# A change to a kernel

A Trainium2 kernel in raw Bass. Each change is traced through the code before it is run; then its result is given, and at the end why.

## The inputs

From the reference program:

~~~python
D_MODEL = 1024
BATCH = 1
SEQ = 128
DEPTH = 1
DEC_BATCH = 1
DEC_SEQ = 512
PAST_LEN = 128
GRID_W = 64
N_HEADS = 8
N_KV_HEADS = 2
GROUP = N_HEADS // N_KV_HEADS
HEAD_DIM = 64
ATTN_WIDTH = N_HEADS * HEAD_DIM
KV_WIDTH = N_KV_HEADS * HEAD_DIM
WINDOW = 128
BLOCK = 128
ROPE_THETA = 10000.0
AXIS_DIM = HEAD_DIM // 2
AXIS_FREQS = AXIS_DIM // 2
CONV_CH = D_MODEL - ATTN_WIDTH
CONV_K = 31
CONV_PAD = CONV_K // 2
IN_WIDTH = ATTN_WIDTH + 2 * KV_WIDTH + 2 * CONV_CH
MIX_WIDTH = ATTN_WIDTH + CONV_CH
N_KEYS = 128
N_EXPERTS = N_KEYS * N_KEYS
PEER_HEADS = 8
PEER_QDIM = 256
PEER_HALF = PEER_QDIM // 2
PEER_TOPK = 16
PEER_TOKEN_BLOCK = 128
EPS = 1e-6
kernel_name = "hybrid_dit_swa_conformer_peer_step"
_drawn_inputs = setup_inputs
def setup_inputs(seed: int = 0) -> dict:
    key = jax.random.key(seed)
    ks = jax.random.split(key, 24)
    f = jnp.float32
    n = lambda k, shape, s: jax.random.normal(k, shape, f) * s
    return {
        "x_prompt": n(ks[0], (BATCH, SEQ, D_MODEL), 1.0),
        "x_sample": n(ks[1], (DEC_BATCH, DEC_SEQ, D_MODEL), 1.0),
        "cache_k": n(ks[2], (DEC_BATCH, DEPTH, PAST_LEN, N_KV_HEADS, HEAD_DIM), 1.0),
        "cache_v": n(ks[3], (DEC_BATCH, DEPTH, PAST_LEN, N_KV_HEADS, HEAD_DIM), 1.0),
        "c": n(ks[4], (DEC_BATCH, D_MODEL), 1.0),
        "c_ctx": n(ks[5], (D_MODEL,), 1.0),
        "norm1": 1.0 + n(ks[6], (DEPTH, D_MODEL), 0.01),
        "norm2": 1.0 + n(ks[7], (DEPTH, D_MODEL), 0.01),
        "w_ada": n(ks[8], (DEPTH, D_MODEL, 6 * D_MODEL), 0.5 * D_MODEL ** -0.5),
        "b_ada": n(ks[9], (DEPTH, 6 * D_MODEL), 0.02),
        "w_in": n(ks[10], (DEPTH, D_MODEL, IN_WIDTH), D_MODEL ** -0.5),
        "w_out": n(ks[11], (DEPTH, MIX_WIDTH, D_MODEL), MIX_WIDTH ** -0.5),
        "q_norm": 1.0 + n(ks[12], (DEPTH, HEAD_DIM), 0.01),
        "k_norm": 1.0 + n(ks[13], (DEPTH, HEAD_DIM), 0.01),
        "attn_sink": n(ks[14], (DEPTH, N_HEADS), 0.5),
        "conv_dw": n(ks[15], (DEPTH, CONV_K, CONV_CH), CONV_K ** -0.5),
        "conv_dw_b": n(ks[16], (DEPTH, CONV_CH), 0.02),
        "conv_ln_g": 1.0 + n(ks[17], (DEPTH, CONV_CH), 0.01),
        "conv_ln_b": n(ks[18], (DEPTH, CONV_CH), 0.02),
        "conv_pw": n(ks[19], (DEPTH, CONV_CH, CONV_CH), CONV_CH ** -0.5),
        "peer_wq": n(ks[20], (DEPTH, D_MODEL, PEER_HEADS * PEER_QDIM), D_MODEL ** -0.5),
        "peer_keys": n(ks[21], (DEPTH, PEER_HEADS, 2, N_KEYS, PEER_HALF), PEER_HALF ** -0.5),
        "peer_u": n(ks[22], (DEPTH, N_EXPERTS, D_MODEL), D_MODEL ** -0.5),
        "peer_v": n(ks[23], (DEPTH, N_EXPERTS, D_MODEL), 1.0),
    }
def setup_inputs(seed=0):
    import zlib
    import numpy as np
    out = dict(_drawn_inputs(seed))
    spreads = {}
    factors = {'cache_k': 3.197,
     'cache_v': 11.356,
     'norm1': 5.718,
     'norm2': 11.131,
     'q_norm': 8.0,
     'k_norm': 5.518,
     'attn_sink': 8.0,
     'conv_dw_b': 4.348,
     'conv_ln_g': 36.58,
     'conv_ln_b': 17.754}
    for name, (base, spread) in spreads.items():
        noise = np.random.default_rng([zlib.crc32(name.encode()), seed]).standard_normal(out[name].shape)
        drawn = base * np.exp(spread * noise) if base else spread * noise
        out[name] = __import__('jax').numpy.asarray(drawn.astype(out[name].dtype))
    for name, factor in factors.items():
        out[name] = (out[name] * factor).astype(out[name].dtype)
    return out
~~~

## The kernel

This version passes the check below. Parts that the changes do not touch are left out, as marked.

~~~python
from contextlib import ExitStack
import concourse.bass as bass
from concourse import mybir
F32 = mybir.dt.float32
F32R = mybir.dt.float32r
BF16 = mybir.dt.bfloat16
U32 = mybir.dt.uint32
ACT = mybir.ActivationFunctionType
ALU = mybir.AluOpType
AX_X = mybir.AxisListType.X
P = 128
D = 1024
DC = D // P
T_L, T_P = 512, 128
N = T_L + T_P
TILES = N // P
TP = TILES - 1
ORDER = (4, 3, 2, 1, 0)
N_GATHER = 2
N_DENSE = TILES - N_GATHER
# ... lines 21 to 28 left out
PH = 8
SB = 2 * PH
TOP = 16
SLOTS = PH * TOP
KEYS = 128
# ... lines 34 to 43 left out
def rank_ranges():
# ... lines 45 to 47 left out
    assert sorted(at) == list(range(CAND)) and all((r <= EARLY) == (k < N_EARLY) for k, r in enumerate(rank))
# ... lines 49 to 57 left out
QK_BLOCK = [b for b, (kind, _) in enumerate(IN_KINDS) if kind in "kq"]
# ... lines 59 to 67 left out
C_ID, C_SEL, C_ROT, C_MASK, C_IOTA, C_SUM, C_COS, C_SIN, C_AT = 0, 128, 130, 258, 898, 1026, 1028, 1540, 2052
C_END = C_AT + CAND
COLS = 32
M_SH1, M_SC1, M_G1, M_SH2, M_SC2, M_G2 = (8 * i for i in range(6))
GSTEPS = SLOTS // 16
# ... lines 73 to 75 left out
N_SUMMED = TILES - N_GATHER
GR = 4
GB = 16
JB = 8
STEPS = KEYS // JB
# ... lines 81 to 86 stand in the diff
        if t == TP:
            spans, m0 = [(0, True, TP, 1)], 2
        elif t == 0:
            spans, m0 = [(0, True, 0, 2), (2, False, 0, 1)], 2
        elif t == T_L // P - 1:
# ... lines 92 to 94 left out
        units.append((t, pair, spans, m0, sum(s[3] for s in spans)))
    return units
UNITS = attention_units()
# ... lines 98 to 100 left out
def build(nc, x_in, wblk, vecs, consts, kctx, vctx, keys, table, ublk, vtab, y_out, o_k, o_v):
    ctx = ExitStack()
    with ctx:
        def sb(name, shape, dt=F32):
            return ctx.enter_context(nc.sbuf_tensor(name, shape, dt))
        def sem(name):
            return ctx.enter_context(nc.semaphore(name))
# ... lines 108 to 111 left out
        mod = sb("mod", [P, 48, 2])
# ... lines 113 to 115 left out
        idxu = sb("idxu", [P, TILES, SLOTS], U32)
        gw = sb("gw", [P, TILES, SLOTS])
        ef = sb("ef", [P, TILES, SLOTS])
        h2tok = sb("h2tok", [P, N_GATHER, D])
# ... lines 120 to 131 left out
        def view(c0, *shape):
            n = 1
            for k in shape:
                n *= k
            flat = slab[:, c0:c0 + n]
            names = "abcd"[:len(shape)]
            if len(shape) == 1:
                return flat
            return flat.rearrange(f"p ({' '.join(names)}) -> p {' '.join(names)}", **dict(zip(names, shape)))
# ... lines 141 to 173 left out
        last_early, last_late = view(35712, N_GATHER, N_EARLY, EARLY), view(36032, N_GATHER, CAND, EARLY)
        half_last_early, half_last_late = view(37312, N_GATHER, EARLY, N_EARLY // 2), view(37472, N_GATHER, EARLY, CAND // 2)
        ex = view(18608, TILES, PH, TOP)
        count = view(19248, CAND * EARLY // 2).bitcast(BF16).rearrange("p (n k) -> p n k", n=CAND)
        accs = (view(9216, 2, D), view(23552, 2, D))
        e1u, e2u = (view(33792 + n, ND).bitcast(U32) for n in (0, ND))
        gnT, away = view(34560, ND), view(34944, 4, KEYS)
        hot_a, hot_b = view(15360, 4, 4, P), view(17408, 4, 4, P)
        gbuf = view(19456, 2, KEYS, TG)
        uraw, vraw = view(5120, 2, 2, DC, P), view(19456, 2, 2, D)
# ... lines 184 to 189 stand in the diff
        whi, uhi, vhi = split("whi", 0, [P, 2, ND]), split("uhi", 768, [P, 2, DC, P]), split("vhi", 3072, [P, 2, D])
        ulo, vlo, wlo = split("ulo", 5120, [P, 4, DC, P]), split("vlo", 19456, [P, 4, D]), split("wlo", 36864, [P, 4, ND])
        mhi, mlo = split("mhi", 19824, [P, DC, N]), split("mlo", 11904, [P, DC, N])
        ohi, olo = split("ohi", 24944, [P, 2, DC, P]), split("olo", 36352, [P, 2, DC, P])
        hhi, hlo = split("hhi", 27648, [P, DC, ND]), split("hlo", 30720, [P, DC, ND])
        g_dram = nc.dram_tensor("g_dram", [KEYS // QUAD, P, NG, QUAD * TG], F32).ap()
        psum = ctx.enter_context(nc.psum_tensor("psum", [P, 8, 512], F32))
        def bank(b, n=1):
            return psum[:, b:b + n, :].rearrange("p a n -> p (a n)")
        ld_vec = sem("ld_vec"); ld_x = sem("ld_x"); ld_con = sem("ld_con"); ld_sel = sem("ld_sel"); ld_key = sem("ld_key"); cond_zero = sem("cond_zero"); ones_set = sem("ones_set"); cond_set = sem("cond_set")
        mod_set = sem("mod_set"); row_copied = sem("row_copied"); ada_tp = sem("ada_tp"); blk_done = sem("blk_done")
        squares = sem("squares"); sums = sem("sums"); sums_read = sem("sums_read"); inverse = sem("inverse"); root = sem("root"); piled = sem("piled")
        scaled = sem("scaled"); h_ready = sem("h_ready"); lin_act = sem("lin_act"); lin_dve = sem("lin_dve"); spread = sem("spread")
        znorm = sem("znorm"); rd_set = sem("rd_set"); root_summed = sem("root_summed"); root_inverse = sem("root_inverse"); rooted = sem("rooted"); rot_done = sem("rot_done"); rot_read = sem("rot_read"); qk_ready = sem("qk_ready"); sc_done = sem("sc_done")
        sc_read = sem("sc_read"); mx_ready = sem("mx_ready"); ex_done = sem("ex_done"); p_ready = sem("p_ready"); tp_done = sem("tp_done")
        tp_read = sem("tp_read"); pv_done = sem("pv_done"); attn_ready = sem("attn_ready"); conv_step = sem("conv_step")
        centred = sem("centred"); yscaled = sem("yscaled"); y_ready = sem("y_ready"); sk_done = sem("sk_done"); sk_read = sem("sk_read")
        slot_summed = sem("slot_summed"); less_set = sem("less_set"); exped = sem("exped"); picked = sem("picked"); found = sem("found"); looked = sem("looked")
        ranked = sem("ranked"); folded = sem("folded"); number_step = sem("number_step"); valued = sem("valued"); valued_early = sem("valued_early"); folded_early = sem("folded_early"); h2_tp = sem("h2_tp"); xg_ready = sem("xg_ready"); shift_laid = sem("shift_laid"); q_scaled = sem("q_scaled"); q_shift = sem("q_shift"); mix_hi = sem("mix_hi"); mix_lo = sem("mix_lo"); out_hi = sem("out_hi"); out_lo = sem("out_lo")
        h2_tok = sem("h2_tok"); dve_step = sem("dve_step"); topk_step = sem("topk_step"); paced = sem("paced")
        paced_pool = sem("paced_pool"); by_slot = sem("by_slot"); slot_number = sem("slot_number"); slot_set = sem("slot_set"); tried = sem("tried"); dense_looked = sem("dense_looked"); halves_set = sem("halves_set")
        hot_a_set = sem("hot_a_set"); hot_b_set = sem("hot_b_set"); hot_c_set = sem("hot_c_set"); away_set = sem("away_set")
        g_made = sem("g_made"); g_first = sem("g_first"); g_laid = sem("g_laid"); hsplit = sem("hsplit"); uhi_set = sem("uhi_set"); ulo_set = sem("ulo_set")
# ... lines 213 to 219 stand in the diff
        u_in, v_in, g_in, g_out = ([sem(f"{n}{i}") for i in range(2)] for n in ("u_in", "v_in", "g_in", "g_out"))
        row_in = [sem(f"row_in{i}") for i in range(GR)]
        block = ctx.enter_context(nc.Block())
        def V(col, n=1):
            return vec[:, col:col + n]
        ident = con[:, C_ID:C_ID + P]
        lin, stat = (bank(0, 2), bank(2, 2)), bank(4, 2)
        def g_group(b):
            per = P // TG
            return ORDER[N_GATHER + b // per] * per + b % per
        def token_of(b):
# ... lines 231 to 236 stand in the diff
        def _(sp):
            def load(blk, n):
                def one(j, i=None):
                    at = blk + j
                    src = wblk[at] if i is None else wblk[bass.ds(i * RING + at, 1)].rearrange("a p c n -> (a p) c n")
                    sp.wait_ge(blk_done, at - RING + 1 if i is None else i * RING + (at - RING + 1))
                    sp.dma_start(ring[:, at % RING], src).then_inc(ring_in[at % RING], 16)
                whole = n // RING
                with sp.Fori(0, whole) as i:
# ... lines 246 to 249 left out
            sp.dma_start(vec[:], vecs).then_inc(ld_vec, 16)
            sp.dma_start(lead[0], wblk[0]).then_inc(lead_in[0], 16)
            sp.dma_start(x[:], x_in).then_inc(ld_x, 16)
            sp.dma_start(con[:, 0:C_ROT], consts[:, 0:C_ROT]).then_inc(ld_sel, 16)
            for j in range(1, N_ADA1):
                sp.dma_start(lead[j], wblk[j]).then_inc(lead_in[j], 16)
            for j in range(RING):
                sp.wait_ge(blk_done, j + 1)
                sp.dma_start(ring[:, j], wblk[S_IN + j]).then_inc(ring_in[j], 16)
            for dst, src in ((con[:, C_ROT:], consts[:, C_ROT:]), (kc, kctx), (vc, vctx)):
                sp.dma_start(dst, src).then_inc(ld_con, 16)
            load(S_IN + RING, S_OUT - S_IN - RING)
            sp.dma_start(keyT, keys).then_inc(ld_key, 16)
            load(S_OUT, S_END - S_OUT)
            vv = vtab.rearrange("(i j two) n -> j i (two n)", i=KEYS, two=2)
            def u_pair(b, r):
                sp.dma_start(uraw[:, b].rearrange("p two c n -> p (two c n)"), ublk[r].rearrange("a p n -> (a p) n")).then_inc(u_in[b], 16)
            def v_pair(b, r):
                sp.dma_start(vraw[:, b].rearrange("p two n -> p (two n)"), vv[r].rearrange("a i n -> (a i) n")).then_inc(v_in[b], 16)
            def weights_quad(b, r):
                sp.dma_start(gin[:, b].rearrange("p g m -> p (g m)"), g_dram[r].rearrange("a i g m -> (a i) (g m)")).then_inc(g_in[b], 16)
            def load_quad(q_, odd, last=False):
                sp.wait_ge(act_done, 4 * q_ - 2)
                u_pair(0, bass.ds(2 * q_, 1))
                sp.wait_ge(out_done, 4 * q_ - 2)
                v_pair(0, bass.ds(2 * q_, 1))
                sp.wait_ge(act_done, 4 * q_)
                u_pair(1, bass.ds(2 * q_ + 1, 1))
                if not last:
                    sp.wait_ge(w_set, 4 * q_)
                    weights_quad(1 - odd, bass.ds(q_ + 1, 1))
                sp.wait_ge(out_done, 4 * q_)
                v_pair(1, bass.ds(2 * q_ + 1, 1))
            def group_out(b, q0, q1, done):
                sp.dma_start(g_dram[q0:q1, :, g_group(b), :].rearrange("q i m -> i q m"),
                             gbuf[:, b % 2].rearrange("p k t -> p (k t)").rearrange("p (q m) -> p q m", m=QUAD * TG)[:, q0:q1, :]).then_inc(done, 16)
            quads = KEYS // QUAD
            sp.wait_ge(blk_done, S_END)
            for b in range(2):
                u_pair(b, slice(b, b + 1))
            for b in range(NG - 1):
                sp.wait_ge(g_laid, 8 * (b + 1))
                group_out(b, 0, quads, g_out[b % 2])
            sp.wait_ge(g_laid, ND // 4)
            group_out(NG - 1, 0, 2, g_first)
            sp.wait_ge(g_out[0], 16 * (NG // 2))
            v_pair(0, slice(0, 1))
            sp.wait_ge(g_out[1], 16 * (NG // 2 - 1))
            sp.wait_ge(g_first, 16)
# ... lines 299 to 301 left out
            v_pair(1, slice(1, 2))
            sp.wait_ge(g_out[1], 16 * (NG // 2))
            with sp.Fori(0, (quads - 2) // 2) as i:
                load_quad(2 * i + 1, 1)
                load_quad(2 * i + 2, 0)
# ... lines 307 to 313 stand in the diff
        def _(pe):
            def weights(seq, i=None):
                if seq < N_ADA1:
                    pe.wait_ge(lead_in[seq], 16)
                    return lead[seq]
# ... lines 319 to 321 left out
            def ada(seq, b, j0=0, j1=ADA_G):
                for j in range(j0, j1):
                    w = weights(seq + j - j0)
                    for c in range(DC):
                        at = COLS * (c % 4)
                        last = pe.matmul(psum[at:at + COLS, b, j * P:(j + 1) * P], scond[:, c, :], w[:, c, :], start=(c < 4), stop=(c >= DC - 4))
                    last.then_inc(blk_done, 1)
            def ada_turn(rows_, b, g):
                for j in range(ADA_G):
                    col = 2 * (ADA_G * g + j)
                    last = pe.matmul(psum[:, b, col:col + 2], rows_[:, j * P:(j + 1) * P], con[:, C_SEL:C_SEL + 2], start=True, stop=True)
# ... lines 333 to 380 left out
            def rotate(c, turns):
# ... lines 382 to 385 left out
                pe.matmul(psum[:, 6, :], con[:, C_ROT:C_ROT + P], z[:, c, 0:T_L], start=True, stop=True).then_inc(rot_done, 1)
# ... lines 387 to 434 left out
            def score(un):
                t, pair, spans, _, _ = UNITS[un]
# ... lines 437 to 460 left out
            def values(un):
                t, pair, spans, _, nk = UNITS[un]
# ... lines 463 to 578 left out
            pe.wait_ge(h2_tok, 2 * N_GATHER)
            for k in range(N_DENSE):
# ... lines 581 to 584 left out
                pe.transpose(psum[:, k, P:2 * P], gw[:, N_GATHER + k, :], ident).then_inc(by_slot, 1)
            pe.wait_ge(mod_set, 2 + N_MID)
            early = [(n, c, k) for n in range(2) for c in range(DC) for k in range(3)]
            for b in range(ND // 4):
# ... lines 589 to 596 left out
                if b == ND // 8:
                    pe.wait_ge(slot_set, N_DENSE)
                    pe.wait_ge(hsplit, 2)
                    pe.wait_ge(ulo_set, 2)
                if b >= ND // 8:
                    n, c, k = early[b - ND // 8]
                    w, m = ((uhi[:, n], hhi), (uhi[:, n], hlo), (ulo[:, n], hhi))[k]
                    last = pe.matmul(psum[:, n, 0:ND], w[:, c, :], m[:, c, :], start=(c == 0 and k == 0), stop=(c == DC - 1 and k == 2))
                    if c == DC - 1 and k == 2:
                        last.then_inc(act_done, 1)
            def activations(n, jj):
# ... lines 608 to 612 left out
                for c in range(DC):
                    for w, m in ((uhi[:, b], hhi), (uhi[:, b], hlo), (ulo[:, jj % 4], hhi)):
                        last = pe.matmul(psum[:, b, 0:ND], w[:, c, :], m[:, c, :], start=(m_ == 0), stop=(m_ == 3 * DC - 1))
                        m_ += 1
                last.then_inc(act_done, 1)
            def outputs(n, jj, start, stop):
# ... lines 619 to 621 left out
                for t in range(N_DENSE):
                    part = slice(t * P, (t + 1) * P)
                    for half in range(2):
                        cols = slice(512 * half, 512 * (half + 1))
                        for k, (w, m) in enumerate(((whi[:, b], vhi[:, b]), (whi[:, b], vlo[:, r]), (wlo[:, r], vhi[:, b]))):
                            last = pe.matmul(psum[:, 2 + 2 * t + half, :], w[:, part], m[:, cols], start=start and k == 0, stop=stop and k == 2)
                last.then_inc(out_done, 1)
# ... lines 629 to 631 left out
                    activations(jj, jj)
                if jj:
                    outputs(jj - 1, jj - 1, jj == 1, False)
            with pe.Fori(1, STEPS) as i:
                for jj in range(JB):
                    activations(i * JB + jj, jj)
                    outputs(i * JB + (jj - 1), jj - 1, False, False)
            outputs(KEYS - 1, JB - 1, False, True)
            for k in range(TILES):
                if k < N_GATHER:
                    pe.wait_ge(summed, k + 1)
                else:
# ... lines 644 to 650 stand in the diff
        @block.scalar
        def _(act):
            def add_shift(half, col):
                for c in range(DC):
                    act.wait_ge(scaled, DC * half + c + 1)
                    act.activation(h[:, c, 0:T_L], h[:, c, 0:T_L], ACT.Identity, bias=mod[:, col + c, 0:1])
                    act.activation(h[:, c, T_L:N], h[:, c, T_L:N], ACT.Identity, bias=mod[:, col + c, 1:2]).then_inc(h_ready, 1)
            act.wait_ge(ld_vec, 16)
# ... lines 659 to 662 left out
            def copy_rows(done, dst, b):
                act.wait_ge(blk_done, done)
                act.copy(dst, psum[:, b, :]).then_inc(row_copied, 1)
# ... lines 666 to 672 left out
            for b, (kind, c) in enumerate(IN_KINDS):
                act.wait_ge(blk_done, in_block(b) + 1)
                src = lin[b % 2][:, 0:N]
                if kind == "v":
                    act.copy(vtok.rearrange("p t n -> p (t n)"), src).then_inc(lin_act, 1)
                elif kind in "kq":
                    act.copy(z[:, c, :], src)
# ... lines 680 to 682 left out
                else:
                    left, right, func = (ga, gap, ACT.Copy) if kind == "a" else (gg, ggp, ACT.Sigmoid)
# ... lines 685 to 708 left out
            def lay(un):
# ... lines 710 to 712 left out
                for j in range(4):
                    k, at = 4 * un + j, 2 * (j % 2) + j // 2
                    act.wait_ge(tp_done, k + 1)
                    act.copy(pt[:, un % 2, 0:nk, at, :], psum[:, 2 * (k % 2), 0:nk * P].rearrange("p (k n) -> p k n", k=nk)).then_inc(tp_read, 1)
            def mixed(un):
                t, pair, _, _, _ = UNITS[un]
                act.wait_ge(pv_done, un + 1)
                act.copy(mix[:, 2 * pair:2 * pair + 2, t * P:(t + 1) * P],
                         psum[:, 1 + 2 * (un % 2), 0:2 * P].rearrange("p (h n) -> p h n", h=2)).then_inc(attn_ready, 1)
# ... lines 722 to 732 left out
            for c in range(CC):
                act.wait_ge(yscaled, c + 1)
                act.activation(y[:, c, :], y[:, c, :], ACT.Silu, bias=V(V_LB + c), scale=V(V_LG + c)).then_inc(y_ready, 1)
            act.dma_start(o_k, z[:, 0, T_L:N]).then_inc(kv_stored, 16)
            act.dma_start(o_v, vtok[:, TP, :]).then_inc(kv_stored, 16)
            act.wait_ge(attn_ready, N_UNITS)
            for c in range(QC):
                act.copy(mhi[:, c], mix[:, c]).then_inc(mix_hi, 1)
            def out_lead(j):
# ... lines 742 to 745 left out
                act.copy(ohi[:, j % 2], ring[:, seq % RING]).then_inc(out_hi, 1)
            for b in range(N_PW):
                act.wait_ge(blk_done, S_PW + b + 1)
                act.copy(mhi[:, QC + b], lin[b % 2][:, 0:N]).then_inc(mix_hi, 1)
# ... lines 750 to 752 left out
            for j in range(N_OUT):
# ... lines 754 to 758 left out
                act.activation(xg[:, j, T_L:N], x[:, j, T_L:N], ACT.Copy, scale=gain[:, 1, 1, j:j + 1]).then_inc(xg_ready, 1)
            act.wait_ge(inverse, 3)
            act.activation(rb[:, 0:N], rb[:, 0:N], ACT.Sqrt).then_inc(root, 1)
            def finish_query(j):
                act.wait_ge(blk_done, S_WQ + j + 1)
                act.copy(qshift[:, j, :], lin[j][:, N:N + 2]).then_inc(q_shift, 1)
# ... lines 765 to 773 left out
            act.copy(hhi[:], h[:, :, 0:ND]).then_inc(hsplit, 1)
            def query(b):
# ... lines 776 to 778 left out
                act.copy(q[:, b % RING, :], lin[b % 2][:, 0:N]).then_inc(lin_act, 1)
            def weights_of(head):
                act.wait_ge(topk_step, head * HEAD_STEPS + 1 + TOP_STEPS)
                act.activation(best_less, top[:, :, 0], ACT.Copy, scale=-1.0).then_inc(less_set, 1)
# ... lines 783 to 806 left out
            for k in range(N_GATHER):
                for half in range(2):
                    act.wait_ge(h2_tp, 2 * k + half + 1)
                    act.copy(h2tok[:, k, 512 * half:512 * (half + 1)], psum[:, 2 * k + half, :]).then_inc(h2_tok, 1)
# ... lines 811 to 816 left out
            def u_lead(n, jj, first=False):
# ... lines 818 to 820 left out
                act.copy(uhi[:, jj % 2], uraw[:, jj // 2 % 2, jj % 2]).then_inc(uhi_set, 1)
# ... lines 822 to 824 left out
            for k in range(N_DENSE):
                t = ORDER[N_GATHER + k]
                act.wait_ge(by_slot, k + 1)
                act.copy(eT[:, t * P:(t + 1) * P], psum[:, k, 0:P]).then_inc(slot_number, 1)
                act.copy(gT[:, t * P:(t + 1) * P], psum[:, k, P:2 * P])
                act.activation(gnT[:, t * P:(t + 1) * P], psum[:, k, P:2 * P], ACT.Copy, scale=-1.0).then_inc(slot_set, 1)
            def distance(b):
# ... lines 832 to 834 left out
                act.activation(away[:, b % 4, :], con[:, C_IOTA:C_IOTA + KEYS], ACT.Abs, bias=e2T[:, col:col + 1], scale=-1.0).then_inc(away_set, 1)
# ... lines 836 to 842 left out
            act.wait_ge(slot_set, N_DENSE)
# ... lines 844 to 847 left out
            for b in range(ND // 4):
# ... lines 849 to 856 left out
                act.copy(gbuf[:, group % 2, :, 4 * m:4 * m + 4],
                         psum[:, 4 + b % 4, :].rearrange("p (t k) -> p k t", t=4)).then_inc(g_laid, 1)
            gwf = gw[:].rearrange("p t s -> p (t s)")
            def v_lead(n, jj, first=False):
                act.wait_ge(v_in[jj // 2 % 2], n * 4 - 4 * (jj % 4) + 16)
                if not (first and jj < 2):
                    act.wait_ge(out_done, n - 1)
                act.copy(vhi[:, jj % 2, :], vraw[:, jj // 2 % 2, jj % 2, :]).then_inc(vhi_set, 1)
            def gelu(n, jj):
                act.wait_ge(act_done, n + 1)
                act.activation(wgt[:, jj % 4, :], psum[:, jj % 2, 0:ND], ACT.Gelu).then_inc(gel_set, 1)
            def w_lead(n, jj):
                act.wait_ge(w_set, n + 1)
                act.copy(whi[:, jj % 2, :], wgt[:, jj % 4, :]).then_inc(whi_set, 1)
            def coefficients(n, jj, static=False):
                for e in range(2):
# ... lines 873 to 877 left out
                    act.activation(cf[:, at:at + 1], gwf[:, g_col], ACT.Copy, scale=ge[:, at:at + 1]).then_inc(coef, 1)
# ... lines 879 to 895 left out
            for jj in range(JB):
                n = KEYS - JB + jj
                v_lead(n, jj)
                if jj + 1 < JB:
                    u_lead(n + 1, jj + 1)
# ... lines 901 to 911 stand in the diff
            def step(ins):
                steps[0] += 1
                return ins.then_inc(dve_step, 1)
            def settle():
                v.wait_ge(dve_step, steps[0])
            def read_mod(k, b, n, col):
                v.wait_ge(ada_tp, k)
                bias = V(V_BADA + col, n).unsqueeze(2).broadcast_to([P, n, 2])
                v.tensor_tensor(mod[:, col:col + n, :], psum[:, b, 0:2 * n].rearrange("p (c k) -> p c k", k=2), bias, ALU.add).then_inc(mod_set, 1)
                v.wait_ge(mod_set, k)
            def norm_gain(half, scale_col, norm_col):
                for k in range(2):
                    step(v.scalar_tensor_tensor(out=gain[:, half, k, :], in0=mod[:, scale_col:scale_col + DC, k], scalar=1.0,
                                                in1=V(norm_col, DC), op0=ALU.add, op1=ALU.mult))
                settle()
            def inverse_mean(k, r, src, width):
                v.wait_ge(sums, k)
                v.tensor_scalar(r, src, 1.0 / width, EPS, ALU.mult, ALU.add).then_inc(sums_read, 1)
                v.wait_ge(sums_read, k)
                v.reciprocal(r, r).then_inc(inverse, 1)
            def rms_scale(half, root_k):
                v.wait_ge(root, root_k)
                for c in range(DC):
                    v.scalar_tensor_tensor(out=h[:, c, 0:T_L], in0=x[:, c, 0:T_L], scalar=gain[:, half, 0, c:c + 1], in1=rb[:, 0:T_L],
                                           op0=ALU.mult, op1=ALU.mult)
                    v.scalar_tensor_tensor(out=h[:, c, T_L:N], in0=x[:, c, T_L:N], scalar=gain[:, half, 1, c:c + 1], in1=rb[:, T_L:N],
                                           op0=ALU.mult, op1=ALU.mult).then_inc(scaled, 1)
            def taps(c, k0, k1):
# ... lines 940 to 951 left out
                if k1 == TAPS:
                    v.wait_ge(conv_step, TAP_OPS * c + TAPS)
                    v.tensor_tensor(y[:, c, :], y[:, c, :], rb, ALU.add).then_inc(conv_step, 1)
# ... lines 955 to 975 left out
            def unit_root(c):
                v.wait_ge(spread, c + 1)
                v.scalar_tensor_tensor(out=z[:, c, :], in0=z[:, c, :], scalar=V(V_QG if c else V_KG), in1=stat[:, 0:N],
                                       op0=ALU.mult, op1=ALU.mult).then_inc(znorm, 1)
# ... lines 980 to 983 left out
            def place_turn(c):
                v.wait_ge(rot_done, c + 1)
                v.tensor_tensor(rope[:, c % 2, 1, :], psum[:, 6, :], con[:, C_SIN:C_SIN + T_L], ALU.mult).then_inc(rot_read, 1)
                settle()
                v.wait_ge(rot_read, c + 1)
                v.tensor_tensor(z[:, c, 0:T_L], rope[:, c % 2, 0, :], rope[:, c % 2, 1, :], ALU.add).then_inc(qk_ready, 1)
# ... lines 990 to 1021 left out
            def mask_and_max(un):
                _, pair, _, m0, nk = UNITS[un]
# ... lines 1024 to 1028 left out
                for j in range(4):
                    v.wait_ge(sc_done, 2 * un + j // 2 + 1)
                    v.tensor_tensor_reduce(out=sm[b][:, j, 0:w], in0=psum[:, 4 + j, 0:w], in1=con[:, C_MASK + m0 * P:C_MASK + m0 * P + w], scale=SCALE,
                                           scalar=sink[:, j:j + 1], op0=ALU.add, op1=ALU.max, accum_out=mx[:, b, j:j + 1]).then_inc(sc_read, 1)
# ... lines 1033 to 1050 left out
            v.tensor_scalar(rb, bank(2, 2)[:, 0:NY], 1.0 / (CC * P), None, ALU.mult).then_inc(sums_read, 1)
            for un in range(N_UNITS):
# ... lines 1053 to 1067 left out
                if un == SQ_UNIT - 1:
                    settle()
                    v.tensor_tensor(ysq[:, 0], ysq[:, 0], ysq[:, 1], ALU.add).then_inc(squares, 1)
# ... lines 1071 to 1074 left out
            for c in range(CC):
                v.tensor_tensor(y[:, c, :], y[:, c, :], rb, ALU.mult).then_inc(yscaled, 1)
# ... lines 1077 to 1113 left out
            def numbers(i):
                v.wait_ge(folded_early, i)
                v.tensor_reduce(ef[:, 0:N_GATHER, bass.ds((i - 1) * TOP, EARLY)], half_early[:, 0:N_GATHER], AX_X, ALU.add).then_inc(looked, 1)
                v.wait_ge(folded, i * N_GATHER)
                v.tensor_reduce(ef[:, 0:N_GATHER, bass.ds((i - 1) * TOP + EARLY, EARLY)], half_late[:, 0:N_GATHER], AX_X, ALU.add).then_inc(looked, 1)
# ... lines 1119 to 1187 left out
            def tried_numbers(k):
                t = N_GATHER + k
                for hit, place, n in ((hit_early, place_early, N_EARLY), (hit_late, place_late, CAND)):
                    v.tensor_tensor(hit[:, t], place[:, t], eid[:, t, 0:n].unsqueeze(2).broadcast_to([P, n, EARLY]), ALU.mult).then_inc(tried, 1)
            def dense_numbers(k):
                t = N_GATHER + k
                for part, hit in enumerate((hit_early, hit_late)):
                    at = (PH - 1) * TOP + EARLY * part
                    v.wait_ge(tried, 2 * k + part + 1)
                    v.tensor_reduce(ef[:, t, at:at + EARLY], hit[:, t].rearrange("p n k -> p k n"), AX_X, ALU.add).then_inc(dense_looked, 1)
# ... lines 1198 to 1217 left out
            for k in range(N_DENSE):
# ... lines 1219 to 1240 left out
                if k == 0:
                    v.wait_ge(folded_early, PH)
                    v.wait_ge(folded, N_GATHER * PH)
                    for part, half in enumerate((half_last_early, half_last_late)):
                        at = (PH - 1) * TOP + EARLY * part
                        v.tensor_reduce(ef[:, 0:N_GATHER, at:at + EARLY], half, AX_X, ALU.add).then_inc(looked, 1)
                    v.wait_ge(looked, 2 * PH)
                    step(v.tensor_copy(idxu[:, 0:N_GATHER], ef[:, 0:N_GATHER]))
# ... lines 1249 to 1252 left out
            v.wait_ge(h2_tok, 2 * N_GATHER)
# ... lines 1254 to 1260 left out
            def weigh(n, jj):
# ... lines 1262 to 1265 left out
                v.tensor_tensor(wb, wb, gin[:, jj // QUAD, :, m * TG:(m + 1) * TG], ALU.mult).then_inc(w_set, 1)
            def dot(n, jj, k, e):
                sl = 2 * jj + e
                v.wait_ge(row_in[sl % GR], 8 * n - 8 * (jj % (GR // 2)) + 16)
                v.scalar_tensor_tensor(out=rows[:, sl % GR, 0:D], in0=rows[:, sl % GR, 0:D], scalar=1.0, in1=h2tok[:, k, :],
                                       op0=ALU.mult, op1=ALU.mult, accum_out=av[:, sl:sl + 1]).then_inc(dots, 1)
            def add_row(n, jj, k, e, first=False):
                sl = 2 * jj + e
                v.wait_ge(coef, 2 * n + (e + 1))
                if not first:
# ... lines 1276 to 1281 stand in the diff
                    v_rest(n, jj)
                    if not (last and jj == JB - 1 or first and jj == 0):
                        u_rest(n + 1, (jj + 1) % JB)
                    weigh(n, jj)
                    dot(n, jj, k, 0)
                    w_rest(n, jj)
                    dot(n, jj, k, 1)
                    for e in range(2):
                        add_row(n, jj, k, e, first and jj == 0 and e == 0)
            expert_step(0, 0, True)
# ... lines 1292 to 1312 stand in the diff
            pool.memset(ones[:], 1.0).then_inc(ones_set, 1)
            def look_up(i, order, hit_early, hit_late, half_early, half_late):
                pool.wait_ge(ranked, i + 1)
                pool.sem_inc(paced_pool, 1)
                pool.tensor_copy(bestf[:], besti).then_inc(number_step, 1)
                pool.wait_ge(number_step, i * NUMBER_STEPS + 1)
                pool.sem_inc(paced_pool, 1)
                pool.tensor_scalar(bestf[:, :, 0, :], bestf[:, :, 0, :], float(KEYS), None, ALU.mult).then_inc(number_step, 1)
                pool.wait_ge(number_step, i * NUMBER_STEPS + 2)
                at = 0
                for i0, rows_, w0, w1 in ID_RUNS:
                    w = w1 - w0
                    shape = [P, TILES, rows_, w]
                    pool.tensor_tensor(eid[:, :, at:at + rows_ * w].rearrange("p h (r w) -> p h r w", r=rows_),
                                       bestf[:, :, 0, i0:i0 + rows_].unsqueeze(3).broadcast_to(shape),
                                       bestf[:, :, 1, w0:w1].unsqueeze(2).broadcast_to(shape), ALU.add).then_inc(number_step, 1)
# ... lines 1329 to 1331 left out
                if len(order) > N_GATHER:
# ... lines 1333 to 1335 left out
                pool.tensor_tensor(hit_early[:, part], place_early[:, part], eid[:, part, 0:N_EARLY].unsqueeze(3).broadcast_to(each), ALU.mult).then_inc(valued_early, 1)
                for k, t in enumerate(order):
                    pool.tensor_tensor(hit_late[:, t], place_late[:, t], eid[:, t, :].unsqueeze(2).broadcast_to([P, CAND, EARLY]), ALU.mult).then_inc(valued, 1)
                    if t < N_GATHER:
                        pool.wait_ge(valued, i * TILES + (k + 1))
                        pool.tensor_tensor(half_late[:, t].rearrange("p k n -> p n k"), hit_late[:, t, 0:CAND // 2], hit_late[:, t, CAND // 2:CAND], ALU.add).then_inc(folded, 1)
                pool.wait_ge(valued_early, i + 1)
                pool.tensor_tensor(half_early[:, 0:N_GATHER].rearrange("p t k n -> p t n k"), hit_early[:, 0:N_GATHER, 0:N_EARLY // 2],
                                   hit_early[:, 0:N_GATHER, N_EARLY // 2:], ALU.add).then_inc(folded_early, 1)
# ... lines 1345 to 1350 left out
            def fetch_pair(n, jj, copies, static=False, wait=True):
                q_ = jj % JB
                half = q_ // 4
                if q_ % 4 == 0:
                    pool.tensor_copy(ixr[:, half, :], idxf[:, 2 * n:2 * n + 8] if static else idxf[:, bass.ds(2 * n, 8)]).then_inc(ix_copied, 1)
                    pool.wait_ge(ix_copied, copies)
                for e in range(2):
                    sl = 2 * q_ + e
                    if wait:
                        pool.wait_ge(row_used, 2 * n + (e + 1 - GR))
                    pool.sem_inc(paced_pool, 1)
                    pool.indirect_dma_start(out=rows[:, sl % GR, :], out_offset=None, in_=table,
                                            in_offset=bass.IndirectOffsetOnAxis(ap=ixr[:, half, sl % 8:sl % 8 + 1], axis=0)).then_inc(row_in[sl % GR], 16)
# ... lines 1364 to 1366 left out
            pool.wait_ge(h2_tok, 2 * N_GATHER)
            pool.memset(accs[0], 0.0).then_inc(acc_set, 1)
            for k in range(N_DENSE):
                pool.wait_ge(halves_set, k + 1)
                if k == N_DENSE - 1:
                    fetch_pair(0, 0, 1, True, False)
                for b in range(k * P // 4, (k + 1) * P // 4):
# ... lines 1374 to 1376 left out
                    for m in range(hot_a_split(b)):
                        last = pool.tensor_scalar(hot_a[:, b % 4, m, :], con[:, C_IOTA:C_IOTA + KEYS], e1T[:, col + m:col + m + 1], None, ALU.is_equal)
# ... lines 1379 to 1382 left out
            pool.memset(accs[1], 0.0).then_inc(acc_set, 1)
            for n in range(2, JB + 1):
                fetch_pair(n, n, n // 4 + 1, True)
            with pool.Fori(1, STEPS - 1) as i:
                for jj in range(JB):
                    fetch_pair(i * JB + (jj + 1), jj + 1, i * 2 + ((jj + 1) // 4 + 1))
# ... lines 1389 to 1394 stand in the diff
    con = np.zeros((P, C_END), np.float32)
    con[:, C_ID:C_ID + P] = np.eye(P)
    for j in range(0, P, COLS):
        con[j, C_SEL] = con[j + 1, C_SEL + 1] = 1.0
    quarter = HD // 4
# ... lines 1400 to 1409 left out
    con[:, C_IOTA:C_IOTA + KEYS] = np.arange(KEYS)
# ... lines 1411 to 1488 left out
~~~

## The check

Each version is built for the chip and then run in the instruction-level simulator with its race detector on. The run must end, and the outputs must be finite and agree with the reference within bounds. A version can fail by a data race, a semaphore race, a deadlock, NaN or inf, wrong values, a read of memory that it has not written, or a refusal by the build. The simulator fills memory that was never written with NaN and refuses most reads of bytes that still belong to an earlier tile.

## Change 1, to the kernel above

~~~diff
--- before.py
+++ after.py
@@ -81,6 +81,7 @@
 TG = 32
 NG = ND // TG
 QUAD = 4
+DVE_FIN = 3
 def attention_units():
     units = []
     for t, pair in ((TP, 0), (0, 0), (TP, 1), (0, 1), *((t, pair) for t in range(1, T_L // P) for pair in range(QC // 2))):
@@ -184,6 +185,7 @@
         rows = view(11264, GR, 2 * D)
         gin = view(33792, 2, NG, QUAD * TG)
         wgt = view(36864, 4, ND)
+        scaled_out = view(33792, 2 * TILES, P)
         slab_at = nc.lookup_mloc(slab).addr
         def split(name, c0, shape):
             return nc.alloc_sbuf_tensor_at(name, shape, F32R, offset=slab_at + 4 * c0)
@@ -213,7 +215,7 @@
         vhi_set = sem("vhi_set"); vlo_set = sem("vlo_set"); act_done = sem("act_done"); gel_set = sem("gel_set"); w_set = sem("w_set")
         whi_set = sem("whi_set"); wlo_set = sem("wlo_set"); out_done = sem("out_done"); row_used = sem("row_used")
         ix_copied = sem("ix_copied"); dots = sem("dots"); gelued = sem("gelued"); coef = sem("coef"); acc_set = sem("acc_set")
-        summed = sem("summed"); evacuated = sem("evacuated"); fin_tp = sem("fin_tp"); fin_read = sem("fin_read"); stored = sem("stored")
+        summed = sem("summed"); evacuated = sem("evacuated"); fin_tp = sem("fin_tp"); fin_read = sem("fin_read"); fin_pool = sem("fin_pool"); fin_scaled = sem("fin_scaled"); stored = sem("stored")
         kv_stored = sem("kv_stored")
         lead_in = [sem(f"lead_in{i}") for i in range(N_ADA1)]
         ring_in = [sem(f"ring_in{i}") for i in range(RING)]
@@ -231,6 +233,11 @@
             return g_group(b * 4 // TG) * TG + b * 4 % TG
         def hot_a_split(b):
             return 1 if b % 4 == 3 else 2
+        def last_x(k, half):
+            t = ORDER[k]
+            return x[:, 4 * half + DVE_FIN, t * P:(t + 1) * P]
+        def out_scale(k, c):
+            return mod[:, M_G2 + c, int(ORDER[k] == TP):int(ORDER[k] == TP) + 1]
         def final_src(k):
             return accs[k][:, 0, :] if k < N_GATHER else rows[:, k - N_GATHER, 0:D]
         @block.sync
@@ -307,7 +314,8 @@
             load_quad(quads - 1, 1, True)
             for k in range(TILES):
                 t = ORDER[k]
-                sp.wait_ge(fin_read, DC * (k + 1))
+                sp.wait_ge(fin_read, 2 * DVE_FIN * (k + 1))
+                sp.wait_ge(fin_pool, 2 * (k + 1))
                 sp.dma_start(y_out[:, :, t * P:(t + 1) * P], x[:, :, t * P:(t + 1) * P]).then_inc(stored, 16)
             sp.wait_ge(stored, 16 * TILES)
         @block.tensor
@@ -644,7 +652,8 @@
                     pe.wait_ge(evacuated, k - N_GATHER + 1)
                 for half in range(2):
                     if k:
-                        pe.wait_ge(fin_read, DC * (k - 1) + 4 * half + 4)
+                        pe.wait_ge(fin_read, DVE_FIN * (2 * (k - 1) + half + 1))
+                        pe.wait_ge(fin_scaled, 2 * (k - 1) + half + 1)
                     for c in range(4):
                         last = pe.transpose(psum[:, half, c * P:(c + 1) * P], final_src(k)[:, (4 * half + c) * P:(4 * half + c + 1) * P], ident)
                     last.then_inc(fin_tp, 1)
@@ -901,11 +910,16 @@
                 gelu(n, jj)
                 w_lead(n, jj)
                 coefficients(n, jj, True)
-            for t in range(N_DENSE):
-                k = N_GATHER + t
-                act.wait_ge(out_done, KEYS)
-                act.wait_ge(summed, N_GATHER)
-                act.copy(final_src(k), bank(2 + 2 * ORDER[k], 2)).then_inc(evacuated, 1)
+            def scale_last(k):
+                for half in range(2):
+                    act.wait_ge(fin_tp, 2 * k + half + 1)
+                    act.activation(scaled_out[:, 2 * k + half, :], psum[:, half, DVE_FIN * P:4 * P], ACT.Copy, scale=out_scale(k, 4 * half + DVE_FIN)).then_inc(fin_scaled, 1)
+            for k in range(TILES):
+                if k < N_DENSE:
+                    act.wait_ge(out_done, KEYS)
+                    act.wait_ge(summed, N_GATHER)
+                    act.copy(final_src(N_GATHER + k), bank(2 + 2 * ORDER[N_GATHER + k], 2)).then_inc(evacuated, 1)
+                scale_last(k)
         @block.vector
         def _(v):
             steps = [0]
@@ -1276,6 +1290,9 @@
                     v.wait_ge(row_used, 2 * n + e)
                 v.scalar_tensor_tensor(out=accs[k][:, e, :], in0=rows[:, sl % GR, D:2 * D], scalar=cf[:, sl:sl + 1], in1=accs[k][:, e, :],
                                        op0=ALU.mult, op1=ALU.add).then_inc(row_used, 1)
+            def sum_rows(k):
+                v.wait_ge(row_used, (k + 1) * SLOTS)
+                v.tensor_tensor(accs[k][:, 0, :], accs[k][:, 0, :], accs[k][:, 1, :], ALU.add).then_inc(summed, 1)
             def expert_step(i, k, first=False, last=False):
                 for jj in range(JB):
                     n = i * JB + jj
@@ -1292,21 +1309,19 @@
             for k in range(N_GATHER):
                 if k == 1:
                     v.wait_ge(acc_set, 2)
+                    sum_rows(0)
                     expert_step(GSTEPS, 1)
                 with v.Fori(k * GSTEPS + 1, (k + 1) * GSTEPS - k) as i:
                     expert_step(i, k)
             expert_step(STEPS - 1, N_GATHER - 1, False, True)
-            v.wait_ge(row_used, N_GATHER * SLOTS)
-            for k in range(N_GATHER):
-                v.tensor_tensor(accs[k][:, 0, :], accs[k][:, 0, :], accs[k][:, 1, :], ALU.add).then_inc(summed, 1)
+            sum_rows(1)
             for k in range(TILES):
-                t = ORDER[k]
-                for c in range(DC):
-                    if c % 4 == 0:
-                        v.wait_ge(fin_tp, 2 * k + c // 4 + 1)
-                    xc = x[:, c, t * P:(t + 1) * P]
-                    v.scalar_tensor_tensor(out=xc, in0=psum[:, c // 4, (c % 4) * P:(c % 4 + 1) * P], scalar=mod[:, M_G2 + c, int(t == TP):int(t == TP) + 1],
-                                           in1=xc, op0=ALU.mult, op1=ALU.add).then_inc(fin_read, 1)
+                for half in range(2):
+                    v.wait_ge(fin_tp, 2 * k + half + 1)
+                    for j in range(DVE_FIN):
+                        c, t = 4 * half + j, ORDER[k]
+                        xc = x[:, c, t * P:(t + 1) * P]
+                        v.scalar_tensor_tensor(out=xc, in0=psum[:, half, j * P:(j + 1) * P], scalar=out_scale(k, c), in1=xc, op0=ALU.mult, op1=ALU.add).then_inc(fin_read, 1)
         @block.gpsimd
         def _(pool):
             pool.memset(scond[:], 0.0).then_inc(cond_zero, 1)
@@ -1389,6 +1404,11 @@
             for jj in range(JB - 1):
                 n = KEYS - JB + jj + 1
                 fetch_pair(n, jj + 1, n // 4 + 1, True)
+            for k in range(TILES):
+                for half in range(2):
+                    pool.wait_ge(fin_scaled, 2 * k + half + 1)
+                    xc = last_x(k, half)
+                    pool.tensor_tensor(xc, xc, scaled_out[:, 2 * k + half, :], ALU.add).then_inc(fin_pool, 1)
     return nc
 def constants():
     import numpy as np
~~~

### Trace

1. Hunks in order.
 - `DVE_FIN = 3` is a new constant.
 - `scaled_out = view(33792, 2 * TILES, P)` is a new slab alias.
 - Semaphores `fin_pool` and `fin_scaled` are new.
 - Helpers `last_x` (x chunks 3 and 7) and `out_scale` (a [P, 1] column of `mod`) are new.
 - SP: the store waits on `fin_read` and `fin_pool`.
 - PE: the reuse of banks 0 and 1 waits on `fin_read` and `fin_scaled`.
 - ACT: evacuations of banks 2 to 7 are interleaved with `scale_last`, which reads banks 0 and 1 and writes `scaled_out`.
 - DVE: `sum_rows(0)` moves between the two gathered tiles, `sum_rows(1)` follows the last step, and the final loop covers three chunks per half.
 - Pool: ten adds into x are appended.

2. Extent of `scaled_out`: 10 * 128 = 1280 words, columns 33792 to 35072. `gin` is `view(33792, 2, NG, QUAD * TG)` with NG = 384 / 32 = 12, so it spans 33792 to 36864, and its half 0 ends at 35328. The alias lies inside half 0 of `gin`. It also covers the dead `e1u`, `e2u`, `gnT` and the first part of `away`. `wgt` and `wlo` begin at 36864 and are untouched. No memory is added.

3. Can ACT write `scaled_out` while `gin` is live? Half 0 holds even quads, and the last is quad 30, read by `weigh` for n = 120 to 123. `w_lead(127)` executes `act.wait_ge(w_set, n + 1)`, which is 128, before the tail. Each `weigh` consumes loaded quad data, and its `w_set` increment is on the reading instruction. The final quad load also skips `weights_quad` through `if not last`. Line `act.wait_ge(w_set, n + 1)` closes this for both the reads and the DMA writes whose data they used.

4. `sum_rows(0)` count. `expert_step(0, 0, True)` plus `Fori(1, 8)` gives 8 steps, 8 `jj` each, 2 `e` each: 128 increments of `row_used`. The wait is `(0 + 1) * 128` = 128, met exactly by rows of tile 0. Next comes `expert_step(8, 1)`, then `Fori(9, 15)`, trips 9 to 14, then step 15: 64 more pairs, 256 in total. `sum_rows(1)` waits for 256. A later step uses `accs[1]` only, so nothing writes `accs[0]` after its sum. The same-engine read after write has its semaphore wait in `v.wait_ge(row_used, (k + 1) * SLOTS)`.

5. Does the early `summed` release something too soon? PE at k = 0 sees 1 early, but it reads only `accs[0][:, 0, :]`, which is final. PE at k = 1 needs 2. ACT needs `summed >= 2` before it writes `rows[:, 0, 0:D]`, and that value comes only after all 256 row uses. Each `add_row` follows a `coef` wait, which depends on its dot, so the reads of the first half of each row are also over. No wait can be met by a different increment, since DVE alone increments `summed`, in order.

6. PE transposes at k = 0 write banks 0 and 1. The previous readers are the Gelu reads for n = 126 and 127. `outputs(KEYS - 1, ...)` multiplies `whi` and `wlo` of n = 127, made from `wgt` after its Gelu, and ACT runs the two Gelus in order. The wait lines inside `outputs` are left out; the unchanged operand dependence is what the tail already relies on. With PE now able to start before DVE's last gather steps, banks 0 and 1 have no DVE reader in those steps: `dot`, `add_row` and `weigh` use SBUF.

7. Reuse of the banks. For k = 1, half 0: `fin_read >= 3` and `fin_scaled >= 1`. For k = 1, half 1: 6 and 2. For k = 4, half 1: `fin_read >= 3 * 8` = 24 and `fin_scaled >= 8`. DVE produces exactly 3 per half and ACT 1 per half, so both readers of the old contents have finished. The write-after-read hazard is closed for every trip.

8. Do ACT and PE block each other? ACT: evacuate 2, scale 0, evacuate 3, scale 1, evacuate 4, scale 2, 3, 4. `scale_last(0)` needs `fin_tp` 1 and 2; PE k = 0 needs only `summed >= 1`. `scale_last(1)` needs `fin_tp` 3 and 4; PE k = 1 needs `summed >= 2` and the scales of 0. PE k = 3 needs `evacuated >= 2`, done before `scale_last(1)`. PE k = 4 needs 3, done before `scale_last(2)`. DVE and Pool wait only on earlier producers. Pool's appended waits follow its last fetch, and no fetch waits on the tail. There is no cycle.

9. Data path of the fourth chunk. `psum[:, half, DVE_FIN * P:4 * P]` is columns 384 to 512, transposed chunk c = 3, matching x chunk 3 or 7. The gate is `mod[:, 40 + c, ...]`, with c up to 7 giving index 47 of 48, and index 1 only for tile 4. ACT writes fp32 to SBUF with a per-partition scale, a form `coefficients` also uses. Pool adds SBUF to SBUF and never touches PSUM. DVE writes chunks 0, 1, 2, 4, 5, 6. The union is all eight, each once, with the same arithmetic up to rounding.

10. Who orders Pool against earlier writers and readers of x? Pool waits `fin_scaled >= 2 * k + half + 1`; ACT reached it through `fin_tp`, and PE through the whole expert pass that depends on the normalised x. Each `scaled_out` slot is written once before its add and never reused. Consecutive Pool adds touch different chunks, so the Q7 cores' lack of mutual order does not matter. SP waits `fin_read >= 6 * (k + 1)` and `fin_pool >= 2 * (k + 1)`, for example 30 and 10 at the last tile: all writes of tile t have completed.

11. Same bank, two engines: does anything order ACT's read of columns 384 to 512 against DVE's reads of columns 0 to 384 in bank `half`? Both wait on the same `fin_tp` value, so nothing does. The Trainium skill's PSUM page states that even a ScalarE read beside a VectorE read in one bank and quadrant raises a collision on silicon. Here both accesses are reads of disjoint bytes, so no value depends on their order, and each is ordered after PE's write and before PE's next one. A detector of conflicting accesses needs a write; one that models bank ports for reads would stop here. The check is run in the simulator, and the code does not show which kind it is. This remains an open hardware hazard and the main uncertainty.

12. Weighing. Counts, aliases, ranges and completion orders agree, and no deadlock or unwritten read appears. The riskiest new overlay is `scaled_out` on `gin`, closed by `act.wait_ge(w_set, n + 1)` at n = 127. The only plausible failure is the unordered ACT and DVE pair of reads in banks 0 and 1, which would count as B. As that pair has no overlapping byte and no write, the forecast is a pass with a material reserve for a bank-level check.

Verdict before the run: it passes the check (chance of passing: 64 in 100).

### Result

The version failed with a data race.

~~~text
PsumBankConflict: PSUM bank conflict (core 0): Activation READ(psum) and the earlier DVE READ(psum) both use PSUM bank 0, partitions 0-31, and nothing orders them: the earlier instruction is DVE instruction #2541 and engine Activation is only synchronized with DVE instructions through #2538.
Prior Instruction I-8727 : DVE TensorScalarPtr out=[dt.float32@x_set+1792:[[5120, 128], [1, 128]]] in=[dt.float32@psum_set+256:[[4096, 128], [1, 128]], dt.float32@mod_set+85:[[96, 128], [1, 1]], dt.float32@x_set+1792:[[5120, 128], [1, 128]]] op0=AluOpType.mult reverse0=False op1=AluOpType.add reverse1=False apply_transpose=False is_tensor_scalar_addr=False is_scalar_tensor_tensor=True is_tensor_tensor_scan=False negate_second_output=False  update:S[fin_read]++1
Current Instruction I-6105 : ACT Activation wait:S[fin_tp]>=1 out=[dt.float32@slab_set+33792:[[38400, 128], [1, 128]]] in=[dt.float32@psum_set+384:[[4096, 128], [1, 128]], 0, dt.float32@mod_set+87:[[96, 128], [1, 1]], 0] func=ActivationFunctionType.Copy  update:S[fin_scaled]++1
~~~

## Trying a fix

Step 11 found this: at k = 0, half 0, ACT reads psum+384 while DVE #2541 reads psum+256, both bank 0; ACT is synchronized only through #2538. A repair must order ACT after that half's three DVE reads; `scale_last` covers both banks with one wait.

~~~diff
--- before.py
+++ after.py
@@ -914,4 +914,5 @@
                 for half in range(2):
                     act.wait_ge(fin_tp, 2 * k + half + 1)
+                    act.wait_ge(fin_read, DVE_FIN * (2 * k + half + 1))
                     act.activation(scaled_out[:, 2 * k + half, :], psum[:, half, DVE_FIN * P:4 * P], ACT.Copy, scale=out_scale(k, 4 * half + DVE_FIN)).then_inc(fin_scaled, 1)
             for k in range(TILES):
~~~

ACT reads bank `half` only after DVE's 3 increments for it: 3 at the first turn, 30 at the last. DVE's next read there follows `fin_tp`, behind PE's wait on `fin_scaled`, so the other direction is closed too. DVE never waits on ACT's scale within a half, so no cycle arises. The remaining risk is a race on the `scaled_out` overlay or the x chunks that the first stop hid. Chance of passing: 88 in 100.

The patched version passed the check.

The run confirms that `act.wait_ge(fin_read, DVE_FIN * (2 * k + half + 1))` removes the conflict in the simulator and that the conflict hid no second stop there; the patched version was not run on a chip. It cures the fault and gives up the overlap of the two engines' reads within a half. "A repair must order ACT after that half's three DVE reads" is too strong: a DVE wait on `fin_scaled` before those reads would also order the pair.

## Why change 1 failed

The deciding rule is in the message and the Trainium skill's PSUM page: two engines that access one bank and quadrant with nothing to order them conflict, even read against read on disjoint columns. The page measured this pair as an error with mostly wrong reader data, so a chip would be harmed wherever the reads overlap (not run). Before the change, DVE alone read the transposed banks 0 and 1 in the tail, while ACT copied `bank(2 + 2 * ORDER[k], 2)`.

The trace in hindsight. Step 11 found the exact pair and wrote that "nothing does" order it. It then assumed that "a detector of conflicting accesses needs a write", which no printed line supports, and step 12 turned this into a pass. The PSUM page that step 11 itself cited counts reads against reads. Step 11 was also wrong that "no value depends on their order": by that page, colliding readers mostly get wrong data.

The printed code, read with that page, showed the conflict before the run: both waits use `2 * k + half + 1` on `fin_tp`, and both operands lie in `psum[:, half, ...]` on all partitions.

Step 7 is right that PE reuse is closed for both readers, but it compared each only with PE, never with the other. The patched version adds that missing comparison as a wait and keeps the split of the work. The recounts in steps 2, 4, 5 and 8 hold.

To carry over. When a change hands part of a PSUM bank's evacuation to a second engine, check that the two readers are ordered or use different banks (or quadrants); disjoint columns and the absence of a write do not make the pair safe.
